# A change to a kernel

A Trainium2 kernel in Tile. Each change is traced through the code before it is run; then its result is given, and at the end why.

## The inputs

From the reference program:

~~~python
D_MODEL = 1024
BATCH = 1
SEQ = 256
DEPTH = 2
CTX_LEN = 256
GRID_W = 64
HEAD_DIM = 64
ROPE_BASE = 10000.0
BLOCK = 128
A_HEADS = 8
A_KV = 2
WINDOW = 128
B_HEADS = 8
B_KV = 2
LRU_WIDTH = D_MODEL
LRU_BLOCKS = 16
LRU_BLOCK_DIM = LRU_WIDTH // LRU_BLOCKS
CONV_W = 4
LRU_C = 8.0
D_FF = 4 * D_MODEL
N_BRANCH = 3
ALPHA = (2 * DEPTH) ** 0.25
BETA = (8 * DEPTH) ** -0.25
LN_EPS = 1e-5
RMS_EPS = 1e-6
NEG_INF = -1e30
IN_COLS = (A_HEADS + 2 * A_KV + B_HEADS + 2 * B_KV) * HEAD_DIM + 2 * LRU_WIDTH + N_BRANCH * D_MODEL
kernel_name = "hybrid_parallel_gated_dit_block"
_drawn_inputs = setup_inputs
def setup_inputs(seed: int = 0) -> dict:
    key = jax.random.key(seed)
    ks = jax.random.split(key, 32)
    f32 = jnp.float32
    L = DEPTH
    bd = LRU_BLOCK_DIM
    def nrm(k, shape, scale):
        return jax.random.normal(k, shape, f32) * scale
    u = jax.random.uniform(ks[17], (L, 2, LRU_WIDTH), f32, 0.9, 0.999)
    p = u ** (1.0 / LRU_C)
    c_lam = jnp.log(p) - jnp.log1p(-p)
    return {
        "x": nrm(ks[0], (BATCH, SEQ, D_MODEL), 1.0),
        "c": nrm(ks[1], (BATCH, D_MODEL), 1.0),
        "ctx": nrm(ks[2], (BATCH, CTX_LEN, D_MODEL), 1.0),
        "c_ctx": nrm(ks[3], (D_MODEL,), 1.0),
        "w_ada": nrm(ks[4], (L, D_MODEL, 6 * D_MODEL), D_MODEL ** -0.5),
        "b_ada": nrm(ks[5], (L, 6 * D_MODEL), 0.02),
        "w_in": nrm(ks[6], (L, D_MODEL, IN_COLS), D_MODEL ** -0.5),
        "a_sink": nrm(ks[7], (L, A_HEADS), 0.5),
        "b_q_gain": 1.0 + nrm(ks[8], (L, HEAD_DIM), 0.02),
        "b_k_gain": 1.0 + nrm(ks[9], (L, HEAD_DIM), 0.02),
        "c_conv_w": nrm(ks[10], (L, CONV_W, LRU_WIDTH), CONV_W ** -0.5),
        "c_conv_b": nrm(ks[11], (L, LRU_WIDTH), 0.02),
        "c_wr": nrm(ks[12], (L, 2, LRU_BLOCKS, bd, bd), bd ** -0.5),
        "c_br": nrm(ks[13], (L, 2, LRU_WIDTH), 0.02),
        "c_wi": nrm(ks[14], (L, 2, LRU_BLOCKS, bd, bd), bd ** -0.5),
        "c_bi": nrm(ks[15], (L, 2, LRU_WIDTH), 0.02),
        "c_lam": c_lam,
        "w_br_a": nrm(ks[18], (L, A_HEADS * HEAD_DIM, D_MODEL), BETA * (A_HEADS * HEAD_DIM) ** -0.5),
        "w_br_b": nrm(ks[19], (L, B_HEADS * HEAD_DIM, D_MODEL), BETA * (B_HEADS * HEAD_DIM) ** -0.5),
        "w_br_c": nrm(ks[20], (L, LRU_WIDTH, D_MODEL), BETA * LRU_WIDTH ** -0.5),
        "w_out": nrm(ks[21], (L, D_MODEL, D_MODEL), BETA * D_MODEL ** -0.5),
        "ln1_g": 1.0 + nrm(ks[22], (L, D_MODEL), 0.02),
        "ln1_b": nrm(ks[23], (L, D_MODEL), 0.02),
        "w_ff1": nrm(ks[24], (L, D_MODEL, D_FF), D_MODEL ** -0.5),
        "w_ff2": nrm(ks[25], (L, D_FF, D_MODEL), BETA * D_FF ** -0.5),
        "ln2_g": 1.0 + nrm(ks[26], (L, D_MODEL), 0.02),
        "ln2_b": nrm(ks[27], (L, D_MODEL), 0.02),
    }
def setup_inputs(seed=0):
    import zlib
    import numpy as np
    out = dict(_drawn_inputs(seed))
    spreads = {}
    factors = {'a_sink': 179.496,
     'b_q_gain': 30.032,
     'b_k_gain': 29.766,
     'c_conv_b': 3.864,
     'c_br': 51.4,
     'c_bi': 25.645}
    for name, (base, spread) in spreads.items():
        noise = np.random.default_rng([zlib.crc32(name.encode()), seed]).standard_normal(out[name].shape)
        drawn = base * np.exp(spread * noise) if base else spread * noise
        out[name] = __import__('jax').numpy.asarray(drawn.astype(out[name].dtype))
    for name, factor in factors.items():
        out[name] = (out[name] * factor).astype(out[name].dtype)
    return out
~~~

## The kernel

This version passes the check below. Parts that the changes do not touch are left out, as marked.

~~~python
from collections import deque
from contextlib import ExitStack
import concourse.bass as bass
import concourse.tile as tile
from concourse import mybir
from concourse._compat import with_exitstack
F32 = mybir.dt.float32
F32R = mybir.dt.float32r
AF = mybir.ActivationFunctionType
ALU = mybir.AluOpType
AX = mybir.AxisListType
D = 1024
KD = D // 128
SEQ = 256
T = 2 * SEQ
DEPTH = 2
HD = 64
FF = 4 * D
ALPHA = (2 * DEPTH) ** 0.25
LN_EPS = 1e-5
RMS_EPS = 1e-6
CTX, LAT = slice(0, SEQ), slice(SEQ, T)
BOTH = slice(0, T)
COL = dict(qA=0, kvA=512, qB=768, kvB=1280, xr=1536, yr=2560, g=3584)
VEC = {}
_VECS = [("c_conv_w", 64), ("c_conv_b", 16), ("c_br", 32), ("c_bi", 32), ("c_lam", 32),
         ("ln1_g", 16), ("ln1_b", 16), ("ln2_g", 16), ("ln2_b", 16), ("b_ada", 96)]
for _n, _k in _VECS:
    VEC[_n] = sum(VEC[n][1] for n in VEC), _k
NVEC = sum(k for _, k in _VECS)
class Kern:
    def __init__(self, tc, es, a):
        self.tc, self.nc, self.a = tc, tc.nc, a
        ec = es.enter_context
        self.pc = ec(tc.tile_pool(name="const", bufs=1))
        self.pl = ec(tc.tile_pool(name="layer", bufs=2))
        self.pg = ec(tc.tile_pool(name="gen", bufs=63))
        self.pw = ec(tc.tile_pool(name="w", bufs=4))
        self.pr = ec(tc.tile_pool(name="raw", bufs=3))
        self.pst = ec(tc.tile_pool(name="stats", bufs=4))
        self.psm = ec(tc.tile_pool(name="small", bufs=24))
        self.pp = ec(tc.tile_pool(name="psum", bufs=8, space=bass.MemoryType.PSUM))
        self.pd = ec(tc.tile_pool(name="dram", bufs=1, space=bass.MemoryType.DRAM))
        self.pe = 0.0
        self.flags = set()
        self.bg = deque()
        self.bg_next = 0.0
        self.hi_act = True
        self.tables = []
    def g(self, name, dt=F32, shape=(128, T)):
        return self.pg.tile(list(shape), dt, tag="g", name=name)
    def ps(self, name):
        return self.pp.tile([128, 512], F32, tag="ps", name=name)
    def sm(self, name, n):
        return self.psm.tile([128, n], F32, tag="sm", name=name)
    def mm(self, out, lhsT, rhs, start, stop, cost=None, **kw):
        n = rhs.free_size()
        self.pe += cost if cost is not None else max(n * 0.42, 107)
        self.nc.tensor.matmul(out, lhsT, rhs, start=start, stop=stop, **kw)
    def tp(self, out, in_):
        if in_.dtype != F32:
            in_ = in_.bitcast(F32)
        self.pe += 107
        n = in_.shape[0]
        self.nc.tensor.transpose(out, in_, self.ident if n == 128 else self.ident[0:n, 0:n])
    def act(self, out, in_, func, **kw):
        ins = self.nc.scalar.activation(out, in_, func, **kw).ins
        table = self.tables[-1][0] if self.tables else None
        if func != table and not (func == AF.Tanh and table in (AF.Exp, AF.Sigmoid, AF.Gelu_apprx_tanh)):
            self.tables.append((AF.Exp if func == AF.Tanh else func, []))
        self.tables[-1][1].append(ins)
    def order_tables(self):
        dep = mybir.DependencyInfo(mybir.DependencyClass.NoSync, mybir.DependencyReason.DATA)
        for (_, before), (_, after) in zip(self.tables, self.tables[1:]):
            for i in after:
                for j in before:
                    self.tc.add_manual_dep(i, j.name, dep)
    def copy(self, eng, out, in_):
        if eng == "a":
            self.nc.scalar.copy(out, in_)
        elif eng == "v":
            self.nc.vector.tensor_copy(out, in_)
        else:
            self.nc.gpsimd.tensor_copy(out, in_)
    def split(self, hi, lo, src, eng="a"):
        self.copy(eng, hi, src)
        self.nc.vector.tensor_tensor(lo, src, hi.bitcast(F32), op=ALU.subtract)
    def v(self, name, i):
        c = VEC[name][0] + i
        return self.vt[:, c:c + 1]
# ... lines 91 to 96 stand in the diff
            return w[r0:r0 + 128 * k, c0:c0 + 256].rearrange("(k p) c -> p k c", p=128)
        for l in range(DEPTH):
            win = a["w_in"][l]
            order = ("xr0 yr0 xr1 yr1 xr2 yr2 xr3 yr3 kvA kvB qA0 qA1 qB0 qB1",
                     "xr0 xr1 yr0 yr1 kvA xr2 yr2 kvB xr3 yr3 qA0 qA1 qB0 qB1")[l]
# ... lines 102 to 113 stand in the diff
            f2 = lambda q: [((l, "f2", q, n), cols(a["w_ff2"][l], 256 * n, 1024 * q), KD) for n in range(4)]
            U += f1(0) + f1(1) + f2(0) + f1(2) + f2(1) + f1(3) + f2(2) + f2(3)
        self.units = U
        self.u_dma = self.u_split = 0
        self.u_cur = -1
        self.raw, self.wt = {}, {}
        self.pieces = deque()
    def emit_dma(self, upto):
        while self.u_dma <= min(upto, len(self.units) - 1):
            i = self.u_dma
            _, src, k = self.units[i]
            raw = self.pr.tile([128, KD, 256], F32, tag="raw", name="raw")
            self.nc.sync.dma_start(out=raw[:, 0:k, :], in_=src)
            self.raw[i] = raw
            self.u_dma += 1
    def queue_split(self, i):
        if i >= len(self.units) or i < self.u_split:
            return
        assert i == self.u_split
        self.u_split += 1
        k = self.units[i][2]
        whi = self.pw.tile([128, KD, 256], F32R, tag="w", name="whi")
        wlo = self.pw.tile([128, KD, 256], F32R, tag="w", name="wlo")
        self.wt[i] = (whi, wlo)
        raw = self.raw.pop(i)
        for p in range(0, k, 2):
# ... lines 140 to 142 left out
            self.pieces.append(piece)
    def flush_pieces(self):
        while self.pieces:
# ... lines 146 to 166 left out
    def tick(self):
# ... lines 168 to 170 left out
        if self.bg and self.pe >= self.bg_next:
            self.bg_step()
    def bg_step(self):
        cost, f, _ = self.bg.popleft()
        f()
        self.bg_next = self.pe + cost
    def drain_bg(self):
        while self.bg:
            self.bg.popleft()[1]()
    def ada_queue(self, l, blocks, extra=False):
        nb, st = len(blocks), {}
        rows_of = slice(0, 32 * nb)
        ks = 4 // nb
        def dma(i):
            pool, tag = (self.pw, "w") if extra and i == KD // ks - 1 else (self.pr, "raw")
            raw = pool.tile([128, ks, nb, 512], F32, tag=tag, name="raw_ada")
            src = self.a["w_ada"][l, 128 * ks * i:128 * ks * (i + 1), :].rearrange("(k p) c -> p k c", p=128)
            if nb == 4:
                self.nc.sync.dma_start(out=raw[:, 0].rearrange("p b c -> p (b c)"),
                                       in_=src[:, 0, 512 * blocks[0]:512 * blocks[0] + 2048])
            else:
                for j, b in enumerate(blocks):
                    self.nc.sync.dma_start(out=raw[:, :, j, :], in_=src[:, :, 512 * b:512 * b + 512])
            st[i] = raw
            if ks * (i + 1) == KD:
                st["b"] = self.g("b_ada")
                for j in range(nb):
                    b = 512 * blocks[j]
                    self.nc.sync.dma_start(out=st["b"][32 * j:32 * j + 32, :],
                                           in_=self.a["b_ada"][l, b:b + 512].partition_broadcast(32))
        def mms(i):
            if i == 0:
                st["ps"] = self.ps("ps_ada")
            raw = st.pop(i)
            for k in range(ks):
                kk = ks * i + k
                for j in range(nb):
                    self.mm(st["ps"][32 * j:32 * j + 32, :], self.silu[:, kk, :], raw[:, k, j, :],
                            kk == 0, kk == KD - 1, tile_position=(0, 32 * j))
            if ks * (i + 1) == KD:
                rows = self.g("ada_rows")
                self.nc.vector.tensor_tensor(rows[rows_of], st["ps"][rows_of], st["b"][rows_of], op=ALU.add)
                self.gate_rows(l, blocks, rows)
                self.ada_fin = lambda: self.ada_finish(l, blocks, rows)
        for i in range(KD // ks):
            self.ada_q.append((lambda i=i: dma(i), lambda i=i: mms(i)))
# ... lines 217 to 226 left out
    def ada_finish(self, l, blocks, rows):
# ... lines 228 to 235 left out
        for j, b in enumerate(blocks):
# ... lines 237 to 248 left out
        for b in blocks:
            what, hf = b // 2, b % 2
            if what in (1, 4):
                which = 0 if what == 1 else 1
# ... lines 253 to 263 left out
    def gate_rows(self, l, blocks, rows):
        gates = [(j, b) for j, b in enumerate(blocks) if b // 2 in (2, 5)]
# ... lines 266 to 273 left out
    def row(self, name, src):
        ts = []
        for hf in range(2):
            t = self.g(name)
            self.nc.sync.dma_start(out=t, in_=src[512 * hf:512 * hf + 512].partition_broadcast(128))
            ts.append(t)
# ... lines 280 to 282 left out
    def setup(self):
# ... lines 284 to 288 left out
        self.silu = pc.tile([128, KD, 32], F32, name="silu")
# ... lines 290 to 307 left out
        self.xd = self.pd.tile([SEQ, D], F32, name="xd")
        self.gd = self.pd.tile([DEPTH, 2, 2, D], F32, name="gd")
        self.ycd = self.pd.tile([KD, 128, T], F32, name="ycd")
# ... lines 311 to 318 left out
        vv = nc.vector
        vv.tensor_scalar(ab, lam, -1.0, None, op0=ALU.mult)
        vv.tensor_tensor(ab, ab, lam, op=ALU.max)
        self.act(e, ab, AF.Exp, scale=-1.0)
        vv.tensor_scalar(s, e, 2.0, None, op0=ALU.add)
        vv.reciprocal(s, s)
        vv.tensor_tensor(y, e, s, op=ALU.mult)
        vv.tensor_tensor(y2, y, y, op=ALU.mult)
        vv.memset(s, 1.0 / 19)
        for n in range(17, 0, -2):
            vv.tensor_tensor(s, s, y2, op=ALU.mult)
            vv.tensor_scalar(s, s, 1.0 / n, None, op0=ALU.add)
        vv.tensor_tensor(s, s, y, op=ALU.mult)
        vv.tensor_scalar(ab, lam, -1.0, 0.0, op0=ALU.mult, op1=ALU.max)
        vv.scalar_tensor_tensor(s, s, 2.0, ab, op0=ALU.mult, op1=ALU.add)
        vv.tensor_scalar(self.sp, s, 8.0, None, op0=ALU.mult)
        vv.tensor_scalar(self.spn, s, -8.0, None, op0=ALU.mult)
    def layer_consts(self, l):
# ... lines 337 to 343 left out
        for n in "qk":
            gt = row[:, 8 + HD * "qk".index(n):8 + HD * "qk".index(n) + HD]
# ... lines 346 to 355 left out
    def cm(self, w, xs, cols, b, k=KD, name="ps_cm"):
        whi, wlo = w
        n = cols.stop - cols.start
# ... lines 359 to 361 left out
        for i in range(k):
            xhi, xlo = xs[i]
            self.mm(o, whi[:, i, bs], xhi[:, cols], i == 0, False)
            self.mm(o, whi[:, i, bs], xlo[:, cols], False, False)
            self.mm(o, wlo[:, i, bs], xhi[:, cols], False, i == k - 1)
            self.tick()
            yield
        self.out = o
    def cm_now(self, *args, **kw):
        for _ in self.cm(*args, **kw):
            pass
        return self.out
    def first_ada(self, q):
        nc, c0 = self.nc, 256 * q
        for k in (2 * q, 2 * q + 1):
            t = self.g("xT")
            nc.sync.dma_start(out=t, in_=self.a["v_tokens"][128 * k:128 * k + 128, :])
            self.x.append(t)
        src = self.a["w_ada"][0, :, 0:2 * D].rearrange("r (j c) -> r j c", j=2)
        ws = []
        for k in range(KD):
            t = self.g("w_ada", shape=(128, 2, 256))
            nc.sync.dma_start(out=t, in_=src[128 * k:128 * k + 128, :, c0:c0 + 256])
            ws.append(t)
        return ws
    def first_mod(self, q, ws):
        p = self.ps("ps_ada")
        for k in range(KD):
            for j in range(2):
                self.mm(p[32 * j:32 * j + 32, 0:256], self.silu[:, k, :], ws[k][:, j, :], k == 0, k == KD - 1,
# ... lines 392 to 395 left out
    def first_h(self, q, rows):
# ... lines 397 to 406 left out
        for i in range(2):
# ... lines 408 to 411 left out
            hi, lo = self.g("h_hi", F32R), self.g("h_lo", F32R)
            self.split(hi, lo, h, "v")
            self.h.append((hi, lo))
        self.pin.append(last)
    def start(self):
# ... lines 417 to 421 left out
        ws.append(self.first_ada(3))
        self.lw = {c: self.lru_weights(0, c) for c in range(2)}
        rows = self.first_mod(0, ws[0])
        for q in range(4):
# ... lines 426 to 430 left out
            for k in range(2):
                for g in self.first[:4 if q < 2 else 2]:
                    if 2 * q + k < KD - 1:
# ... lines 434 to 438 left out
    def lru_weights(self, l, c):
        nc = self.nc
        raw = self.g("gw_raw", shape=(128, 4, 128))
        nc.sync.dma_start(out=raw, in_=self.a["v_gate"][l, c])
        hi, lo = self.gw[c % 2]
        nc.gpsimd.tensor_copy(hi, raw)
        nc.gpsimd.tensor_tensor(lo, raw, hi.bitcast(F32), op=ALU.subtract)
        return hi, lo
    def conv(self, l, c, p, cols):
# ... lines 448 to 451 left out
        xc, hi, lo = (t[:, cols] for t in self.xc[c])
        r3 = p.rearrange("p (s t) -> p s t", t=SEQ)
        x3 = xc.rearrange("p (s t) -> p s t", t=SEQ)
        nc.scalar.activation(xc, p, AF.Identity, scale=w(1), bias=self.v("c_conv_b", 8 * l + c))
        for j, d in ((0, -1), (2, 1), (3, 2)):
            lo_, n = max(0, -d), SEQ - abs(d)
            o = x3[:, :, lo_:lo_ + n]
            nc.vector.scalar_tensor_tensor(o, r3[:, :, lo_ + d:lo_ + d + n], w(j), o, op0=ALU.mult, op1=ALU.add)
        self.split(hi, lo, xc, "v")
    def gates(self, l, c):
        nc = self.nc
        whi, wlo = self.lw.pop(c)
        xc, hi, lo = self.xc[c]
        for d in range(2):
            ps = []
            for j in range(2):
                p = self.ps("ps_gate")
                i = 2 * d + j
                self.mm(p, whi[:, i, :], hi, True, False)
                self.mm(p, whi[:, i, :], lo, False, False)
                self.mm(p, wlo[:, i, :], hi, False, True)
                ps.append(p)
# ... lines 474 to 479 left out
    def lru_rest(self, l, batch, cols):
        nc, bg = self.nc, self.bg
# ... lines 482 to 484 left out
        for k in cd:
# ... lines 486 to 492 left out
            bg.append((self.LRU_PACE[l], f, True))
        for k in cd:
            def f(k=k):
# ... lines 496 to 500 left out
                st[k].append(q)
            bg.append((self.LRU_PACE[l], f, True))
        for k in cd:
# ... lines 504 to 506 left out
            bg.append((self.LRU_PACE[l], f, True))
# ... lines 508 to 513 left out
        bg.append((4 * self.LRU_PACE[l], f, True))
        for c in batch:
            for d in range(2):
# ... lines 517 to 524 left out
                bg.append((self.LRU_PACE[l], f, True))
            def f(c=c):
                hf, hb = st.pop((c, 0))[3], st.pop((c, 1))[3]
                yr = self.yr.pop(c)
                nc.vector.tensor_tensor(hf[:, cols], hf[:, cols], hb[:, cols], op=ALU.add)
                nc.vector.tensor_tensor(hf[:, cols], hf[:, cols], yr[:, cols], op=ALU.mult)
                st[c] = hf
                self.xc.pop(c)
            bg.append((self.LRU_PACE[l], f, True))
        for c in batch:
            bg.append((100, lambda c=c: nc.sync.dma_start(out=self.ycd[c][:, cols], in_=st.pop(c)[:, cols]), True))
    def lru(self, l):
        nc = self.nc
        cols = BOTH if l == 0 else LAT
# ... lines 539 to 546 left out
        def yr_blocks(b):
# ... lines 548 to 550 left out
            for i in range(2):
# ... lines 552 to 554 left out
                else:
                    p = self.cm_now(w, self.h, cols, i)
                self.yr[2 * b + i] = p
        def finish(b):
            rest = deque()
            for step in self.bg:
                if step[2]:
                    step[1]()
                else:
                    rest.append(step)
            self.bg = rest
            for c in (2 * b, 2 * b + 1):
                y = self.g("yr")
                self.act(y[:, cols], self.yr[c], AF.Gelu_apprx_tanh)
# ... lines 569 to 571 left out
            self.lru_rest(l, (2 * b, 2 * b + 1), cols)
# ... lines 573 to 616 left out
    def tm(self, w, tbs, evac, xs=None):
        xs = xs or self.h
        whi, wlo = w
        for tb in tbs:
# ... lines 621 to 623 left out
            for i in range(KD):
# ... lines 625 to 627 left out
                self.mm(o, hlo[:, ts], whi[:, i, :], False, i == KD - 1)
                self.tick()
                yield
            evac(tb, o)
    def post(self, x, nh, t, tabs, rs, stack):
        nc = self.nc
        x3 = x.rearrange("p (n d) -> p n d", d=HD)
        def norm():
            if rs is not None:
                nc.gpsimd.tensor_tensor(x3, x3, rs()[:, :, None].to_broadcast([128, nh, HD]), op=ALU.mult)
                if t is None:
                    nc.gpsimd.tensor_tensor(x3, x3, tabs[2][:, None, :].to_broadcast([128, nh, HD]), op=ALU.mult)
        def rope():
# ... lines 641 to 651 left out
            nc.vector.tensor_tensor(x3, x3, c[:, None, :].to_broadcast([128, nh, HD]), op=ALU.mult)
            nc.vector.tensor_tensor(x3, x3, u, op=ALU.add)
        return [(300 if rs is not None else 0, norm, False), (1000 if t is not None else 0, rope, False),
                (500, stack, False)]
    def queue_stages(self, lists):
        for st in zip(*lists):
            self.bg.extend(st)
    def rms_scale(self, ss, n):
        nc = self.nc
        self.act(ss[:, 0:n], ss[:, 0:n], AF.Sqrt, scale=1.0 / HD, bias=self.eps_rms)
        nc.vector.reciprocal(ss[:, 0:n], ss[:, 0:n])
    def sumsq(self, x, nh, out):
        nc = self.nc
        sq = self.g("sq", shape=(128, nh, HD))
        nc.gpsimd.tensor_tensor(sq, x.rearrange("p (n d) -> p n d", d=HD), x.rearrange("p (n d) -> p n d", d=HD),
                                op=ALU.mult)
        self.bg.append((400, lambda: nc.vector.tensor_reduce(out, sq, axis=AX.X, op=ALU.add), False))
    def kstack(self, l, br, tb, x):
        nc = self.nc
        ks = self.g("kstk", F32R, (128, 2, 2, 2, HD))
        x3 = x.rearrange("p (n d) -> p n d", d=HD)
        for r in range(2):
            nc.scalar.copy(ks[:, :, 0, r, :], x3)
        for r in range(2):
            nc.vector.tensor_tensor(ks[:, :, 1, r, :], x3, ks[:, :, 0, 0, :].bitcast(F32), op=ALU.subtract)
        self.ks[br, tb] = ks
        if all((br, t) in self.ks for t in range(4)):
            self.flags.add((l, "k", br))
    def qstack(self, l, br, gr, tb, x):
# ... lines 681 to 687 stand in the diff
    def heads(self, l, br, tbs, nh, x_of, tabs, stack, gr=None):
        if gr != 1 and br == "B":
            self.lists, self.ss = [], self.sm("ss", 32)
        if br == "B":
            lists, ss = self.lists, self.ss
            end = len(tbs) if gr is None else 2 * len(tbs)
        def evac(tb, o):
            x = self.g("qk", shape=(128, nh * HD))
            x_of(tb, o, x)
            t = tb - 2 if tb >= 2 else None
            if br == "A":
                self.queue_stages([self.post(x, nh, t, (self.rc, self.rs), None, lambda: stack(tb, x))])
                return
            i = nh * len(lists)
            self.sumsq(x, nh, ss[:, i:i + nh])
            lists.append(self.post(x, nh, t, tabs, lambda: ss[:, i:i + nh], lambda: stack(tb, x)))
            if len(lists) == end:
                self.bg.append((600, lambda: self.rms_scale(ss, nh * end), False))
                self.queue_stages(lists)
        return evac
    def kv(self, l, br):
        w = self.take((l, "kv" + br))
        self.vv[br] = self.g("v", shape=(128, 4, 128))
        def x_of(tb, o, x):
            self.nc.scalar.copy(self.vv[br][:, tb, :], o[:, 128:256])
            self.nc.scalar.copy(x, o[:, 0:128])
        yield from self.tm(w, range(4), self.heads(l, br, range(4), 2, x_of, self.tab["k"],
                                                   lambda tb, x: self.kstack(l, br, tb, x)))
    def q(self, l, br, gr):
        w = self.take((l, "q" + br, gr))
        tbs = (2, 3, 0, 1) if l == 0 else (2, 3)
        yield from self.tm(w, tbs, self.heads(l, br, tbs, 4, lambda tb, o, x: self.nc.scalar.copy(x, o),
                                              self.tab["q"], lambda tb, x: self.qstack(l, br, gr, tb, x), gr))
    def k_stage(self, br, gr):
        kt = []
        for x in range(2):
            p = self.ps("ps_kT")
            for tb in range(4):
                self.tp(p[:, 128 * tb:128 * tb + 128], self.ks[br, tb][:, gr, x].rearrange("p r d -> p (r d)"))
            t = self.g("kT", F32R)
            self.copy("av"[x], t, p)
            kt.append(t)
        self.kt = kt
    def q_stage(self, u):
        br, gr, tb = u
        qs = self.qs.pop(u)
        p = self.ps("ps_qT")
        for j in range(4):
            self.tp(p[:, 128 * j:128 * j + 128], qs[:, j].rearrange("p r d -> p (r d)"))
        t = self.g("qT", F32R, (128, 4, 128))
        self.copy("a", t, p.rearrange("p (j t) -> p j t", j=4))
        self.qt[u] = t
    def s_step(self, u, j0, st):
        nc = self.nc
        br, gr, tb = u
        lat = tb >= 2
        nk, nb = (T, 2) if lat else (SEQ, 1)
        qt = self.qt[u]
        banks = [self.ps("ps_s") for _ in range(nb)]
        sc = [banks[0][:, 0:nk], banks[1][:, 0:nk] if lat else banks[0][:, nk:2 * nk]]
        for i in range(2):
            for x in range(2):
                self.mm(sc[i], qt[:, j0 + i, :], st["kt"][x][:, 0:nk], x == 0, x == 1)
        mx, den = self.sm("mx", 2), self.sm("den", 2)
        if lat:
            for i in range(2):
                if br == "A":
                    b = tb - 2
                    o = sc[i][:, SEQ + 128 * (1 - b):SEQ + 128 * (1 - b) + 128]
# ... lines 757 to 765 left out
        ps = []
        for i in range(2):
# ... lines 768 to 771 left out
            ps.append(p)
# ... lines 773 to 776 left out
            nc.vector.tensor_tensor(den, den, es, op=ALU.add)
        nc.vector.reciprocal(den, den)
        for i in range(2):
            nc.vector.tensor_scalar(ps[i], ps[i], den[:, i:i + 1], None, op0=ALU.mult)
        st["p"] += ps
    def t_step(self, u, kc, st):
        p = self.ps("ps_pT")
        for j in range(4):
            self.tp(p[:, 128 * j:128 * j + 128], st["p"][j][:, 128 * kc:128 * kc + 128])
        t = self.g("pT", shape=(128, 4, 128))
        self.copy("a", t, p.rearrange("p (j t) -> p j t", j=4))
        st["pt"][kc] = t
    def pv_step(self, u, kc, st, last):
        br, gr, tb = u
        if kc == 0:
            st["o"] = self.ps("ps_pv")
        t = st["pt"].pop(kc)
        for j in range(2):
            self.mm(st["o"][64 * j:64 * j + 64, 0:256], self.vv[br][:, kc, 64 * gr:64 * gr + 64], t[:, j::2, :],
                    kc == 0, last, cost=228)
        if last:
            for i in range(2):
                hi, lo = (y[:, 128 * tb:128 * tb + 128] for y in self.y[br][2 * gr + i])
                self.split(hi, lo, st["o"][:, 128 * i:128 * i + 128])
    LAGS = ((1600, 6000, 1700, 3000, 700, 3), (1600, 6000, 1700, 3000, 700, 3))
    def attention(self, l):
        todo = deque((br, gr, tb) for br in "AB" for gr in range(2) for tb in ((2, 3, 0, 1) if l == 0 else (2, 3)))
        left = {br: sum(u[0] == br for u in todo) for br in "AB"}
        live = []
        s_next = t_next = 0.0
        lag_q, lag_s, lag_t, pace_s, pace_t, depth_u = self.LAGS[l]
        while todo or live:
            now, soonest, step = self.pe, None, None
            for un in live:
                u, st = un["u"], un["st"]
                opts = []
                if un["pv"] < un["t"]:
                    opts.append((un["t_at"][un["pv"]] + lag_t, "pv"))
                if un["s"] == 2 and un["t"] < un["n"]:
                    opts.append((max(un["s_at"] + lag_s, t_next), "t"))
                if un["s"] < 2:
                    opts.append((max(un["q_at"] + lag_q, s_next), "s"))
                for at, what in opts:
                    if at <= now:
                        step = (un, what)
                        break
                    soonest = at if soonest is None else min(soonest, at)
                if step:
                    break
            if step is None and todo and len(live) < depth_u:
                u = todo[0]
                br, gr, tb = u
                if (l, "k", br) in self.flags and (l, "q") + u in self.flags:
                    if tb == 2:
                        self.k_stage(br, gr)
                        if gr == 0:
                            self.y[br] = [(self.g("y_hi", F32R), self.g("y_lo", F32R)) for _ in range(4)]
                    todo.popleft()
                    self.q_stage(u)
                    live.append(dict(u=u, st=dict(p=[], pt={}, kt=self.kt), s=0, t=0, pv=0, n=4 if tb >= 2 else 2,
                                     t_at=[], q_at=self.pe))
                    yield
                    continue
                if not live:
                    yield "need"
                    continue
            if step is None:
                if self.idle_filler:
                    self.pe = soonest
                else:
                    yield "wait"
                continue
            un, what = step
            u, st = un["u"], un["st"]
            if what == "pv":
                last = un["pv"] == un["n"] - 1
                self.pv_step(u, un["pv"], st, last)
                un["pv"] += 1
                if last:
                    live.remove(un)
                    left[u[0]] -= 1
                    if left[u[0]] == 0:
                        self.flags.add((l, "y", u[0]))
            elif what == "t":
                self.t_step(u, un["t"], st)
                un["t"] += 1
                un["t_at"].append(self.pe)
                t_next = self.pe + pace_t
            else:
                self.s_step(u, 2 * un["s"], st)
                un["s"] += 1
                un["s_at"] = self.pe
                s_next = self.pe + (pace_s if u[2] >= 2 else pace_s / 2)
                if un["s"] == 2:
                    self.qt.pop(u)
# ... lines 872 to 882 stand in the diff
                        self.nc.sync.dma_start(out=yc[c][:, cols], in_=self.ycd[c][:, cols])
                else:
                    for c in range(3 * n - 3, min(3 * n, KD)):
                        hi, lo = self.g("y_hi", F32R), self.g("y_lo", F32R)
                        self.split(hi[:, cols], lo[:, cols], yc[c][:, cols], "a")
                        self.y["C"].append((hi, lo))
                    if n == 3:
                        self.flags.add((l, "y", "C"))
            for b in range(2):
# ... lines 892 to 898 stand in the diff
        k = KD if br == "c" else KD // 2
        while (l, "y", br.upper()) not in self.flags:
            yield "need"
        ys = self.y.pop(br.upper())
        for n in range(4):
            w = self.take((l, "br", br, n))
# ... lines 905 to 914 stand in the diff
                if last:
                    hi, lo = self.g("m_hi", F32R), self.g("m_lo", F32R)
                    self.split(hi[:, cols], lo[:, cols], m[:, cols], "a")
                    self.m[i] = (hi, lo)
    def start_residual(self, l, which):
        self.tbs = range(4) if l == 0 else range(2, 4)
        self.gate = {s: self.row("gate", self.gd[l, which - 1, s]) for s in range(2) if s or l == 0}
        self.stats = {tb: self.pst.tile([128, 4, 6], F32, tag="st", name="stats") for tb in self.tbs}
    def residual(self, n, tb, o, last):
        nc = self.nc
        hf, c = n // 2, slice(256 * (n % 2), 256 * (n % 2) + 256)
        t = self.g("res")[:, 0:256]
        x = self.x[tb][hf][:, c]
        nc.vector.tensor_tensor(t, o, self.gate[tb // 2][hf][:, c], op=ALU.mult)
        (nc.vector if last else nc.gpsimd).tensor_tensor(x, x, t, op=ALU.add)
        if last:
            nc.vector.bn_stats(self.stats[tb][:, n, :], x)
    def unit(self, key, w, xs, tbs, last):
        for _ in self.tm(w, tbs, lambda tb, o: self.residual(key[-1], tb, o, last), xs):
            pass
    def moments(self, tb):
        nc = self.nc
        mv, rstd = self.sm("mv", 2), self.sm("rstd", 1)
        nc.vector.bn_aggr(mv, self.stats.pop(tb))
        self.act(rstd, mv[:, 1:2], AF.Sqrt, bias=self.eps_ln)
        nc.vector.reciprocal(rstd, rstd)
        return mv[:, 0:1], rstd
# ... lines 942 to 947 left out
    def ln_t(self, tb):
        if tb % 2 == 0:
            self.zt = [self.ps("ps_z") for _ in range(4)]
        c = 128 * (tb % 2)
        for k in range(KD):
            z = self.x[tb][k // 4][:, 128 * (k % 4):128 * (k % 4) + 128]
            self.tp(self.zt[k // 2][:, 256 * (k % 2) + c:256 * (k % 2) + c + 128], z)
    def ln_h(self, l, which, s):
# ... lines 956 to 958 left out
        for k in range(KD):
            h = self.g("hf")[:, 0:SEQ]
            nc.scalar.activation(h, self.zt[k // 2][:, 256 * (k % 2):256 * (k % 2) + 256], AF.Identity,
                                 scale=self.dv("gs", *nxt, k, s), bias=self.dv("bs", *nxt, k, s))
            hi, lo = self.hn[k]
            nc.vector.tensor_copy(hi[:, c], h)
            (nc.gpsimd if s == 0 or k % 2 else nc.vector).tensor_tensor(lo[:, c], h, hi[:, c].bitcast(F32),
                                                                        op=ALU.subtract)
    def ln_rows(self, l, which):
        return [self.row("ln_row", self.a[f"ln{which}_{x}"][l]) for x in "gb"]
# ... lines 969 to 978 left out
    def tail_units(self, l, which, keys, xs):
# ... lines 980 to 982 left out
        else:
            self.hn = [(self.g("h_hi", F32R), self.g("h_lo", F32R)) for _ in range(KD)]
        if l:
            for tb, j in ((2, 0), (3, 0), (2, 1), (3, 1)):
# ... lines 987 to 991 left out
                elif j:
# ... lines 993 to 1029 left out
    def wout(self, l):
        self.start_residual(l, 1)
        self.x = {}
        for tb in self.tbs:
# ... lines 1034 to 1036 left out
            for hf in range(2):
                t = self.g("x")
                self.nc.sync.dma_start(out=t, in_=src[r, 512 * hf:512 * hf + 512])
                self.x[tb].append(t)
        for n in range(2):
            self.unit((l, "wo", n), self.take((l, "wo", n)), self.m_hl(), self.tbs, True)
        self.tail_units(l, 1, [(l, "wo", 2), (l, "wo", 3)], self.m_hl())
        self.m = {}
    def m_hl(self):
        return [self.m[i] for i in range(KD)]
    def ff1_evac(self, p, cols, f):
        nc = self.nc
        n = cols.stop - cols.start
# ... lines 1050 to 1052 left out
        self.split(f[0][:, cols], f[1][:, cols], r, "v")
    def mlp(self, l):
        cols = BOTH if l == 0 else LAT
        f = {}
        def f1(q, ns=range(4)):
            for n in ns:
                w = self.take((l, "f1", q, n))
                for b in range(2):
                    p = self.cm_now(w, self.h, cols, b)
                    t = (self.g("f_hi", F32R), self.g("f_lo", F32R))
                    self.ff1_evac(p, cols, t)
                    f.setdefault(q, []).append(t)
# ... lines 1065 to 1069 left out
        if l == 0:
            ws = [self.take((l, "f1", 0, 0)), self.take((l, "f1", 0, 1), prefetch=False)]
            f[0] = [(self.g("f_hi", F32R), self.g("f_lo", F32R)) for _ in range(4)]
# ... lines 1073 to 1096 left out
    def pair(self, main, filler, ratio):
        tm = tf = 0.0
        self.idle_filler = False
        hold = False
        def run(gen):
            t0 = self.pe
            r = next(gen, "end")
            return r, self.pe - t0
        while True:
            if self.idle_filler or (tm * ratio <= tf and not hold):
                r, d = run(main)
                if r == "end":
                    return
                tm += d
                if r is None:
                    continue
                if r == "need" and self.bg and self.idle_filler:
                    self.bg_step()
                    continue
                assert not (r == "need" and self.idle_filler)
                if r == "need":
                    tm = tf = 0.0
                hold = True
            r, d = run(filler)
            hold = False
            tf += d
            if r == "end":
                self.idle_filler = True
            elif r == "need":
                r, d = run(main)
                if r == "end":
                    return
                if r == "need":
                    self.bg_step()
                elif r == "wait":
                    self.pe += 200
    @staticmethod
    def run(gen):
        for _ in gen:
# ... lines 1136 to 1146 stand in the diff
            self.run(self.kv(l, "B"))
            self.run(self.q(l, "A", 0))
        def filler():
            if l == 0:
# ... lines 1151 to 1159 stand in the diff
            pass
# ... lines 1161 to 1168 stand in the diff
    nc = tc.nc
    K = Kern(tc, es, a)
    dbg = a.get("dbg", {})
    def dump(name, tiles):
        if name in dbg:
            for i, t in enumerate(tiles):
                nc.sync.dma_start(out=dbg[name][i], in_=t if t.dtype == F32 else t.bitcast(F32))
    K.dump = dump
    K.out_ap = out
    K.plan_units()
    K.setup()
# ... lines 1180 to 1186 stand in the diff
def _constants():
    import numpy as np
    inv = np.float32(10000.0) ** (-np.arange(16, dtype=np.float32) / np.float32(16))
    t = np.arange(SEQ)
    cos = np.zeros((SEQ, HD), np.float32)
    sin = np.zeros((SEQ, HD), np.float32)
    for h, pos in ((0, t // 64), (1, t % 64)):
        ang = pos.astype(np.float32)[:, None] * inv[None, :].astype(np.float32)
        for r, sgn in ((0, -1.0), (1, 1.0)):
            c0 = 32 * h + 16 * r
            cos[:, c0:c0 + 16] = np.cos(ang.astype(np.float64))
            sin[:, c0:c0 + 16] = sgn * np.sin(ang.astype(np.float64))
    rows = lambda z: np.ascontiguousarray(z.reshape(2, 128, HD).transpose(1, 0, 2))
    i = np.arange(128)
    mask = np.zeros((128, 2, 128), np.float32)
    mask[:, 0, :] = np.where(i[None, :] <= i[:, None], 0.0, -1e30)
    mask[:, 1, :] = np.where(i[None, :] >= i[:, None], 0.0, -1e30)
    flat = [z.reshape(128, -1) for z in (np.eye(128, dtype=np.float32), rows(cos), rows(sin), mask)]
    return {"k_const": np.concatenate(flat, axis=1)}
def _layout(i):
    import numpy as np
    rows = lambda *names: np.concatenate([i[n].reshape(-1, 128) for n in names])
    w = np.stack([i["c_wr"], i["c_wi"]], axis=2).reshape(DEPTH, 2, 2, KD, 2, 64, 64)
    w = w.transpose(0, 3, 4, 5, 1, 2, 6).reshape(DEPTH, KD, 2, 64, 4, 64)
    gate = np.zeros((DEPTH, KD, 2, 64, 4, 2, 64), np.float32)
    for b in range(2):
        gate[:, :, b, :, :, b] = w[:, :, b]
    return {
        "v_tokens": np.ascontiguousarray(np.concatenate([i["ctx"][0], i["x"][0]]).T),
        "v_cond": np.ascontiguousarray(rows("c_ctx", "c").T),
        "v_cols": np.ascontiguousarray(rows(*(n for n, _ in _VECS)).T),
        "v_layer": np.concatenate([i["a_sink"], i["b_q_gain"], i["b_k_gain"]], axis=1),
        "v_gate": gate.reshape(DEPTH, KD, 128, 4, 128),
    }
def kernel(**inputs):
# ... lines 1222 to 1224 left out
    from concourse import mybir as _mybir
    from concourse.bass_utils import run_bass_kernel_spmd as _run
# ... lines 1227 to 1240 left out
~~~

## The check

Each version is built for the chip and then run in the instruction-level simulator with its race detector on. The run must end, and the outputs must be finite and agree with the reference within bounds. A version can fail by a data race, a semaphore race, a deadlock, NaN or inf, wrong values, a read of memory that it has not written, or a refusal by the build. The simulator fills memory that was never written with NaN and refuses most reads of bytes that still belong to an earlier tile. Tile gives a tile its slot at its first write; tiles of one tag take their slots in the order in which the code first writes them, while other ready work may be reordered; a deadlock over slots is found when the kernel is built. The race detector takes semaphore waits and drains, with what follows from them, as order. Queue order serves between TensorE's matmuls and transposes, except in the row-tile case below; on another engine it does not order a compute instruction's write after an earlier compute instruction's read, whatever the distance. It also counts as data races, when nothing orders them, two engines on one PSUM bank and 32-partition quadrant, reads included; two matmuls from different row tiles of one tiling mode into one bank and quadrant; and two Pool instructions in which different Q7 cores both read or both write the same 16 partitions, the cores being counted from each operand's start partition. A wait on an engine's compute instruction covers its earlier compute instructions. Most reads of SBUF or PSUM bytes last written under another tensor's name are refused, padding included.

## Change 1, to the kernel above

~~~diff
--- before.py
+++ after.py
@@ -91,6 +91,8 @@
     def vr(self, name, i, n):
         c = VEC[name][0] + i
         return self.vt[:, c:c + n]
+    MERGE = ([('g', 'a'), ('br', 'a'), ('g', 'b'), ('br', 'b'), ('g', 'c'), ('br', 'c')],
+             [('g', 'a'), ('g', 'c'), ('br', 'c'), ('br', 'a'), ('g', 'b'), ('br', 'b')])
     def plan_units(self):
         a, U = self.a, []
         def cols(w, c0, r0=0, k=KD):
@@ -102,12 +104,13 @@
             for n in order.split():
                 key = (n,) if n[:2] == "kv" else (n[:2], int(n[2]))
                 U.append(((l,) + key, cols(win, COL[key[0]] + 256 * sum(key[1:])), KD))
-            for j, br in enumerate("abc"):
-                k = KD if br == "c" else KD // 2
+            for what, br in self.MERGE[l]:
                 for n in range(4):
-                    U.append(((l, "g", br, n), cols(win, COL["g"] + 1024 * j + 256 * n), KD))
-                for n in range(4):
-                    U.append(((l, "br", br, n), cols(a["w_br_" + br][l], 256 * n, 0, k), k))
+                    if what == "g":
+                        U.append(((l, "g", br, n), cols(win, COL["g"] + 1024 * "abc".index(br) + 256 * n), KD))
+                    else:
+                        k = KD if br == "c" else KD // 2
+                        U.append(((l, "br", br, n), cols(a["w_br_" + br][l], 256 * n, 0, k), k))
             for n in range(4):
                 U.append(((l, "wo", n), cols(a["w_out"][l], 256 * n), KD))
             f1 = lambda q: [((l, "f1", q, n), cols(a["w_ff1"][l], 1024 * q + 256 * n), KD) for n in range(4)]
@@ -681,7 +684,7 @@
         nc = self.nc
         qs = self.g("qstk", F32R, (128, 4, 2, HD))
         x3 = x.rearrange("p (n d) -> p n d", d=HD)
-        nc.scalar.copy(qs[:, :, 0, :], x3)
+        (nc.gpsimd.tensor_copy if True else nc.scalar.copy)(qs[:, :, 0, :], x3)
         nc.vector.tensor_tensor(qs[:, :, 1, :], x3, qs[:, :, 0, :].bitcast(F32), op=ALU.subtract)
         self.qs[br, gr, tb] = qs
         self.flags.add((l, "q", br, gr, tb))
@@ -872,11 +875,13 @@
             yield
     def merge_gates(self, l, br):
         cols = BOTH if l == 0 else LAT
-        self.tg = []
+        self.tg[br] = []
         for n in range(4):
             w = self.take((l, "g", br, n))
             if br == "c":
                 if n == 0:
+                    while any(step[2] for step in self.bg):
+                        self.bg_step()
                     self.y["C"] = []
                     yc = [self.g("yc") for c in range(KD)]
                     for c in range(KD):
@@ -892,7 +897,7 @@
                 yield from self.cm(w, self.h, cols, b)
                 t = self.g("tg")
                 self.act(t[:, cols], self.out, AF.Tanh, scale=0.5)
-                self.tg.append(t)
+                self.tg[br].append(t)
     def merge_branch(self, l, br, first, last):
         nc = self.nc
         cols = BOTH if l == 0 else LAT
@@ -905,10 +910,10 @@
             for b in range(2):
                 yield from self.cm(w, ys, cols, b, k)
                 i = 2 * n + b
-                t = self.tg[i][:, cols]
+                t = self.tg[br][i][:, cols]
                 nc.vector.scalar_tensor_tensor(t, t, 1.0, self.out, op0=ALU.add, op1=ALU.mult)
                 if first:
-                    self.m[i] = self.tg[i]
+                    self.m[i] = self.tg[br][i]
                     continue
                 m = self.m[i]
                 nc.vector.tensor_tensor(m[:, cols], m[:, cols], t, op=ALU.add)
@@ -1136,11 +1141,10 @@
             pass
     def layer(self, l):
         a = self.a
-        if l == 0:
-            for g in ((4, 5, 6, 7), (8, 9, 10, 11)):
-                self.ada_queue(0, g)
+        for g in ((4, 5, 6, 7), (8, 9, 10, 11)):
+            self.ada_queue(l, g)
         self.layer_consts(l)
-        self.ks, self.qs, self.qt, self.vv, self.y, self.m = {}, {}, {}, {}, {}, {}
+        self.ks, self.qs, self.qt, self.vv, self.y, self.m, self.tg = {}, {}, {}, {}, {}, {}, {}
         self.lru(l)
         if l == 0:
             self.run(self.kv(l, "A"))
@@ -1151,9 +1155,12 @@
                 yield from self.q(l, "A", 1)
             yield from self.q(l, "B", 0)
             yield from self.q(l, "B", 1)
-            for br in "abc":
-                yield from self.merge_gates(l, br)
-                yield from self.merge_branch(l, br, br == "a", br == "c")
+            brs = [br for what, br in self.MERGE[l] if what == "br"]
+            for what, br in self.MERGE[l]:
+                if what == "g":
+                    yield from self.merge_gates(l, br)
+                else:
+                    yield from self.merge_branch(l, br, br == brs[0], br == brs[-1])
         fl = filler()
         self.pair(self.attention(l), fl, (1.2, 1.2)[l])
         for _ in fl:
@@ -1161,8 +1168,7 @@
         self.h = None
         self.wout(l)
         if l == 0:
-            for g in ((0, 1, 2, 3), (4, 5, 6, 7), (8, 9, 10, 11)):
-                self.ada_queue(1, g)
+            self.ada_queue(1, (0, 1, 2, 3))
         self.mlp(l)
 @with_exitstack
 def hybrid_block_kernel(es: ExitStack, tc: tile.TileContext, a: dict, out: bass.AP):
@@ -1180,7 +1186,7 @@
     K.start()
     K.layer(0)
     K.layer(1)
-    K.order_tables()
+    pass
 _INS = ['x', 'ctx', 'w_ada', 'b_ada', 'w_in', 'w_br_a', 'w_br_b', 'w_br_c', 'w_out', 'ln1_g', 'ln1_b',
         'w_ff1', 'w_ff2', 'ln2_g', 'ln2_b']
 _OUTS = [((1, SEQ, D), 'float32')]
~~~

### Trace

1. Hunks in the diff's order.
- `MERGE` is a new class table: layer 0 keeps g,br for a, b, c; layer 1 gets g a, g c, br c, br a, g b, br b.
- `plan_units` builds weight units from `MERGE[l]`.
- `qstack`: the first copy moves from ScalarE to GpSimd (tag "g", SBUF).
- `merge_gates`: `self.tg` is keyed by branch, and a `bg` flush precedes the `yc` loads.
- `merge_branch` reads `self.tg[br]`.
- `layer` queues ada groups 4-7 and 8-11 at the start of each layer, resets `tg`, and has the filler follow `MERGE[l]`.
- The layer-1 ada queue before `mlp(0)` shrinks to blocks 0-3.
- `order_tables()` becomes `pass`.

2. Weight order. For layer 1 the units are ga0-3, gc0-3, brc0-3, bra0-3, gb0-3, brb0-3, and the filler takes the same keys in the same order. Columns: `COL["g"] + 1024 * "abc".index(br)` gives 3584, 4608 and 5632 as before. `k` is KD for c and 4 otherwise, which matches `merge_branch`. This part is consistent.

3. `qstack` on GpSimd. The source `x` is an SBUF "g" tile and the output is F32R in SBUF; `lru_weights` does the same fp32 to F32R copy there. No PSUM operand appears. The following VectorE subtraction reads `qs[:, :, 0, :]` across engines, an order Tile supplies by semaphore. Legal.

4. Is `ycd` written before the reads at gate c? The stores sit in `bg` as steps with flag True. The loop `while any(step[2] for step in self.bg): self.bg_step()` traces them all before `dma_start(out=yc[c]..., in_=self.ycd[c]...)`. This closes the question of early reads, and Tile orders the DRAM tile.

5. `first` and `last` in layer 1. `brs` = [c, a, b]. Branch c is first: `self.m[i] = self.tg[br][i]`, with t already (1+tg)*out. Branch a adds, and b adds with last=True and splits to m_hi/m_lo. The three terms are the same sum. With separate lists, the gate c tiles do not replace the gate a tiles. The values are right.

6. Ada. In layer 1, groups 4-7 and 8-11 are queued at the layer's start, as in layer 0, and their gates (blocks 4, 5 and 10, 11) are needed from `wout` on. Blocks 0-3 feed layer 1's first h and remain before `mlp(0)`. The dispatch lines of `ada_q` are left out. Each group adds `b_ada` and `ada_rows` to tag "g", and groups 4-7 and 8-11 also `gate_rows`, all briefly. `order_tables` only recorded NoSync edges for ScalarE table order; removing it takes away no semaphore wait.

7. Slots of tag "g": `bufs=63`, one slot per tile. What is live in layer 1 at the end of gate c?
- h: 8 pairs = 16; gate b still reads it later through `self.cm(w, self.h, ...)`.
- `tg["a"]`: 8, unread until br a, which now comes after br c.
- `tg["c"]`: 8.
- `y["C"]`: 8 pairs = 16, read by each of the eight `cm` calls of br c, so held to its end.
Sum: 48. In the old order gate c came after br b; that state was also h 16 + m 8 + tg 8 + yC 16 = 48, but with attention over and yA, yB already read.

8. Is attention over here in the new order? Branch c requires only flag (l,"y","C"), so nothing makes the filler wait for A or B. Filler cost in layer 1: a 256-column `cm` is 24 matmuls at about 107.5, so 2580. q B0 and q B1 are four token blocks, 10.3k. Gate a is 20.6k and gate c 20.6k. Gate c ends near 51.5k.

9. Attention cost in layer 1: 8 units. Each: `q_stage` 4*107 = 428, two `s_step` of 4*215 = 1720 in all, four `t_step` = 1712, four `pv_step` = 1824; sum 5684. Four `k_stage` of 856 make 3424. Total about 48.9k. `pair` runs main only while `tm * 1.2 <= tf`, so at filler 51.5k main has at most about 43k. It finishes no earlier than filler 59k, inside br c (51.5k to 72k). Delays on `bg` push it later only. Attention therefore overlaps late gate c and br c, most likely in branch B.

10. Live set in that overlap: the 48, plus yA 4 pairs = 8 (written by A's last `pv_step`s and read only in br a), making 56. Seven slots remain. For B: `vv["B"]` 1, `kt` 2, one unit's p tiles 4, a pT 1, giving 8, so 64; with yB's first two pairs (4) it is 68, and up to three units may be live (`depth_u` 3). If A were still running instead, B's `ks` (4), both `vv` and the waiting qs tiles take similar room.

11. Could later work free the slots? yC is freed only by br c's last `cm`, and tg a by br a. Br c allocates no "g" tile, so it might run ahead of a blocked first write. Its banks, though, come from tag "ps", first written in code order. A blocked p tile stops `t_step`, whose `ps_pT` transposes are a first write in "ps"; a blocked pT stops the first `pv_step` and its `ps_pv`. Every later `ps_cm` of br c queues behind these. So the "g" tile waits for br c's reads, br c waits for its bank, and that bank waits for the "g" tile: a cycle.

12. A milder case: had attention already ended, the set would be 48 + yA 8 + yB 8 = 64, one over, and br c could drain past a single waiting tile. Step 9 shows attention is not ended then. The lines allocating layer 1's h condition (980-982) and some `s_step` p lines (768-771) are left out; the printed `self.hn` branch and `ps.append(p)` support 16 and 4, assuming those p tiles use tag "g".

13. Weighing. Weights, sums, flush and the GpSimd copy hold. The one fault is slot demand: moving gate c and br c ahead of br a, with attention live, keeps about 64 to 70 tiles alive against 63. The forecast is a deadlock over slots of tag "g", found in the build.

Verdict before the run: it deadlocks (chance of passing: 24 in 100).

### Result

The version deadlocked.

~~~text
DeadlockException: Deadlock detected!
Tile pT_12749 (needed by I-12750, InstTensorCopy from kernel.py::80) is waiting for a slot of tag 'g' of pool 'gen' (bufs=63); all of that tag's slots are held by h_hi_9166, h_hi_9168, h_hi_9170, h_hi_9172, h_hi_9174, h_hi_9176, h_hi_9178, h_hi_9180, h_lo_9167, h_lo_9169, h_lo_9171, h_lo_9173, h_lo_9175, h_lo_9177, h_lo_9179, h_lo_9181, kT_12333, kT_12340, p_12584, p_12586, p_12640, p_12642, qT_12706, tg_11737, tg_11818, tg_11915, tg_11988, tg_12077, tg_12155, tg_12277, tg_12355, tg_12426, tg_12473, tg_12591, tg_12653, tg_12728, v_10576, y_hi_11311, y_hi_11313, y_hi_11315, y_hi_11317, y_hi_122 [cut]
Tile whi_12919 (needed by I-12927, InstTensorCopy from kernel.py::80) is waiting for a slot of tag 'w' of pool 'w' (bufs=4); all of that tag's slots are held by whi_12655, whi_12792, wlo_12656, wlo_12793.
Tile ps_s_12829 (needed by I-12832, InstMatmult from kernel.py::59) is waiting for a slot of tag 'ps' of pool 'psum' (bufs=8); all of that tag's slots are held by ps_cm_12730, ps_cm_12804, ps_pT_12744, ps_pT_12813, ps_pv_12680, ps_s_12757, ps_s_12758, ps_s_12828.
Tile raw_13032 (needed by I-13033, InstDMACopy from kernel.py::129) is waiting for a slot of tag 'raw' (without tag= or offset=, a tile's tag is its name) of pool 'raw' (bufs=3); all of that tag's slots are held by raw_12657, raw_12794, raw_12921.
If the tiles on a line above must be live at the same time, raise bufs= for their tag or give some of them another tag.
  line 1243, in kernel: with _tile.TileContext(nc) as tc:
~~~

## Trying a fix

Steps 7 to 11 found it: `pT_12749` lacks one of 63 "g" slots. The cut list shows 16 `h` and 13 `tg` tiles, eight of them gate a's. A repair must retire gate a's tiles and `yA` before gate c; layer 1's `MERGE` order decides that.

~~~diff
--- before.py
+++ after.py
@@ -93,5 +93,5 @@
         return self.vt[:, c:c + n]
     MERGE = ([('g', 'a'), ('br', 'a'), ('g', 'b'), ('br', 'b'), ('g', 'c'), ('br', 'c')],
-             [('g', 'a'), ('g', 'c'), ('br', 'c'), ('br', 'a'), ('g', 'b'), ('br', 'b')])
+             [('g', 'a'), ('br', 'a'), ('g', 'c'), ('br', 'c'), ('g', 'b'), ('br', 'b')])
     def plan_units(self):
         a, U = self.a, []
~~~

Branch a turns its eight gate tiles into `m` and frees `yA` before gate c. Gate c then ends at h 16, m 8, tg 8, yC 16 and yB 8, or 56. About seven slots remain for attention tiles still live, which should be few, since branch a's cost puts attention near its end. Units and filler both follow `MERGE`. The risk is the ada tiles now queued in layer 1, whose dispatch is left out; a pass is likely. Chance of passing: 77 in 100.

The patched version passed the check.

The run confirms that running br a before gate c is enough for the build and the check; it was not run on a chip. The patch cures the fault for the check. It gives up gate c ahead of br a; c still precedes b. "A repair must retire" is too strong: layer 1's `merge_gates` and `merge_branch` use only columns `LAT`, so packing two tiles per slot could be another way. Attention's nearness to its end is an inference: by the costs of steps 8 and 9, with 10.3k for br a, gate c ends near 61.9k of filler and attention no earlier than 59k, but lags, `bg` delays and the left-out ada dispatch are not counted. How many slots the patched version fills at its peak is not printed.

## Why change 1 failed

The rule that decides the case comes from the stated check: one tag's tiles take their slots at first write, in code order, and this holds for the banks of "ps" as well as for "g". A later `tg` or `y_hi` tile therefore cannot overtake `pT_12749` in "g". A later `ps_cm` still gets a bank while one is free, as `ps_cm_12804` did, but a bank whose result needs a new "g" tile is not given back. Once all eight banks are held, `ps_s_12829` waits and every later `ps_cm` queues behind it, so the reads of br c and br a that would free "g" slots are not reached.

In the kernel before the change, br b waited for flag "B" before gate c began, so attention had ended and yA and yB had been read.

On a chip. The build stops while the instructions are being ordered, so no program exists and nothing reaches a chip.

The trace in hindsight. The forecast was right. The slot counts of steps 7 and 10 and the two-tag cycle of step 11 decided it, though step 11 puts that cycle in the wrong stage. The sums 48, 56, 64, 68 and 64 (step 12) recount, as do 5684 and 48.9k.

Step 11 is false in place: 'the "g" tile waits for br c's reads, br c waits for its bank'. With only 13 of the 16 `tg` tiles of gates a and c holding slots, gate c is unfinished, and its own `ps_cm` tiles are stuck before br c is reached. "Every later `ps_cm` of br c queues behind these" is too strong here: the blocked `pT_12749` did not by itself close the "ps" tag, which in this run stopped when its eight banks were held. Step 10 leaves out qT, of which the message shows 1. Steps 7 and 10 also leave out the `yc` tiles: gate c loads eight into tag "g" at its start and each is held until its split, so demand can pass 63 before gate c's end.

The failing run settles step 12's doubts: p tiles hold "g" slots, layer 1's h takes 16, and attention was still live.

To carry over. When a change reorders producers and consumers that share one slot tag with a concurrently paced stream, add up every live tile at each new overlap, including those whose reader moved later. Compare with `bufs` before the reordered stage ends, not only at its end.
